# A change to a kernel

A Trainium2 kernel in Tile. Each change is traced through the code before it is run; then its result is given, and at the end why.

## The inputs

From the reference program:

~~~python
D_MODEL = 2048
BATCH = 1
SEQ = 256
DEPTH = 1
HEAD_DIM = 128
NSA_HEADS = 8
NSA_KV_HEADS = 2
NSA_GROUP = NSA_HEADS // NSA_KV_HEADS
CMP_BLOCK = 32
CMP_STRIDE = 16
CMP_HIDDEN = 256
SEL_BLOCK = 64
SEL_TOP = 8
WINDOW = 512
MLA_HEADS = 8
MLA_Q_RANK = 384
MLA_KV_RANK = 256
MLA_NOPE_DIM = 128
MLA_ROPE_DIM = 64
MLA_V_DIM = 128
ROPE_THETA = 10000.0
D_FF = 5632
Q_BLOCK = 128
EPS = 1e-6
NEG = -1e30
FORCE_SCORE = 1e4
NSA_WIDTH = NSA_HEADS * HEAD_DIM
MLA_WIDTH = MLA_HEADS * MLA_V_DIM
MIX_WIDTH = NSA_WIDTH + MLA_WIDTH
NSA_KV_WIDTH = NSA_KV_HEADS * HEAD_DIM
MLA_QK_DIM = MLA_NOPE_DIM + MLA_ROPE_DIM
IN_SPLITS = (NSA_WIDTH,) + (NSA_KV_WIDTH,) * 6 + (NSA_HEADS * 3, MLA_Q_RANK, MLA_KV_RANK, MLA_ROPE_DIM)
IN_DIM = sum(IN_SPLITS)
kernel_name = "hybrid_nsa_mla_macaron_layer"
~~~

The reference program's inputs, by name, type and shape:

~~~text
x: float32 [1, 256, 2048]
ffn1_norm: float32 [1, 2048]
ffn1_w_gate: float32 [1, 2048, 5632]
ffn1_w_up: float32 [1, 2048, 5632]
ffn1_w_down: float32 [1, 5632, 2048]
mix_norm: float32 [1, 2048]
w_in: float32 [1, 2048, 3288]
nsa_q_norm: float32 [1, 128]
nsa_k_norm: float32 [1, 3, 128]
nsa_cmp_pos_k: float32 [1, 32, 128]
nsa_cmp_w1_k: float32 [1, 4096, 256]
nsa_cmp_w2_k: float32 [1, 256, 128]
nsa_cmp_pos_v: float32 [1, 32, 128]
nsa_cmp_w1_v: float32 [1, 4096, 256]
nsa_cmp_w2_v: float32 [1, 256, 128]
mla_q_a_norm: float32 [1, 384]
mla_w_uq: float32 [1, 384, 1536]
mla_kv_a_norm: float32 [1, 256]
mla_w_ukv: float32 [1, 256, 2048]
mla_q_norm: float32 [1, 192]
mla_k_norm: float32 [1, 192]
out_norm_nsa: float32 [1, 1024]
out_norm_mla: float32 [1, 1024]
w_out: float32 [1, 2048, 2048]
ffn2_norm: float32 [1, 2048]
ffn2_w_gate: float32 [1, 2048, 5632]
ffn2_w_up: float32 [1, 2048, 5632]
ffn2_w_down: float32 [1, 5632, 2048]
~~~

## The kernel

This version passes the check below. Parts that the changes do not touch are left out, as marked.

~~~python
from contextlib import ExitStack
import numpy as np
import concourse.bass as bass
from concourse import mybir
F32 = mybir.dt.float32
F32R = mybir.dt.float32r
I32 = mybir.dt.int32
AF = mybir.ActivationFunctionType
ALU = mybir.AluOpType
PSUM = bass.MemoryType.PSUM
P = 128
T = 256
D = 2048
C = D // P
FF = 5632
NF = FF // P
CH = 11
NCH = NF // CH
EPS = 1e-6
BIG = -1e30
RAW, SPLIT, ACC = 4, 4, 4
NEVER = 1e9
G_FFN1, G_MIX, G_FFN2 = 0, 16, 32
G_ONSA, G_OMLA, G_CKV, G_CQ = 48, 56, 64, 66
G_NQ, G_NK, G_MQ, G_MK = 69, 70, 73, 74
NPAR = 75
def _layout(inp):
    f = {k: np.asarray(v)[0] for k, v in inp.items()}
    o = {}
    def cols(v, n):
        return v.reshape(n, P).T
    o["x"] = f["x"].T.reshape(C, P, T).transpose(1, 0, 2)
    o["par"] = np.concatenate(
        [cols(f["ffn1_norm"], 16), cols(f["mix_norm"], 16), cols(f["ffn2_norm"], 16),
         cols(f["out_norm_nsa"], 8), cols(f["out_norm_mla"], 8), cols(f["mla_kv_a_norm"], 2),
         cols(f["mla_q_a_norm"], 3), cols(f["nsa_q_norm"], 1), f["nsa_k_norm"].T,
         cols(f["mla_q_norm"][:P], 1), cols(f["mla_k_norm"][:P], 1)], axis=1)
    o["rgain"] = np.stack([np.broadcast_to(f[n][P:], (P, 64)) for n in ("mla_q_norm", "mla_k_norm")], axis=1)
    w = np.stack([f["ffn1_w_gate"][:, :2 * P], f["ffn1_w_up"][:, :2 * P]], axis=1)
    o["first"] = w.reshape(4, 4, P, 2, 2, P).transpose(0, 2, 1, 4, 3, 5).reshape(4, P, 4 * 4 * P)
    for n in ("ffn1", "ffn2"):
        for m in ("gate", "up"):
            w = f[f"{n}_w_{m}"]
            o[f"{n}_{m}"] = w.reshape(C, P, NF, P).transpose(2, 1, 0, 3).reshape(NF, P, C * P)
        w = f[f"{n}_w_down"]
        o[f"{n}_down"] = w.reshape(NCH, CH, P, C, P).transpose(0, 3, 2, 1, 4).reshape(NCH, C, P, CH * P)
    w = f["w_in"]
    def rows4(lo, hi):
        return w[:, lo:hi].reshape(4, 4, P, hi - lo).transpose(0, 2, 1, 3).reshape(4, P, 4 * (hi - lo))
    o["w_q"] = np.stack([rows4(0, 512), rows4(512, 1024)])
    o["w_cmp"] = w[:, 1024:1536].reshape(C, P, 4, P).transpose(2, 1, 0, 3).reshape(4, P, C * P)
    o["w_sel"] = rows4(1536, 2048)
    o["w_win"] = rows4(2048, 2560)
    o["w_gcq"] = rows4(2560, 2968)
    o["w_ckv"] = rows4(2968, 3288)
    for n in "kv":
        o[f"w1{n}"] = f[f"nsa_cmp_w1_{n}"].reshape(4, 8, P, 256).transpose(0, 2, 1, 3).reshape(4, P, 8 * 256)
        o[f"w2{n}"] = f[f"nsa_cmp_w2_{n}"].reshape(2, P, P).transpose(1, 0, 2)
    o["pos"] = np.stack([f["nsa_cmp_pos_k"].T, f["nsa_cmp_pos_v"].T], axis=1)
    o["w_uq"] = f["mla_w_uq"].reshape(3, P, 4, 384).transpose(2, 1, 0, 3).reshape(4, P, 3 * 384)
    o["w_ukv"] = f["mla_w_ukv"].reshape(2, P, 4, 512).transpose(2, 1, 0, 3).reshape(4, P, 2 * 512)
    o["w_out"] = f["w_out"].reshape(2, 8, P, 8, 256).transpose(0, 3, 2, 1, 4).reshape(2, 8, P, 8 * 256)
    o["ident"] = np.eye(P, dtype=np.float32)
    o["fold"] = np.concatenate([np.eye(64), np.eye(64)]).astype(np.float32)
    i = np.arange(P)[:, None]
    j = np.arange(T)[None, :]
    ok0, ok1 = j[:, :P] <= i, j <= i + P
    dist = np.concatenate([np.where(ok0, j[:, :P] - i, 0), np.where(ok1, j - i - P, 0)], axis=1)
    okay = np.concatenate([ok0, ok1], axis=1)
    slopes = 2.0 ** (-np.arange(1, 9, dtype=np.float32))
    o["mask"] = np.where(okay, 0.0, BIG).astype(np.float32)
    o["alibi"] = np.where(okay[None], slopes[:, None, None] * dist[None], BIG).astype(np.float32)
    n = np.arange(32)
    t = np.arange(T)
    okc = (n[None, :] < 15) & (n[None, :] * 16 + 31 <= t[:, None])
    bc = np.where(okc[:, None, :], -slopes[None, :, None] * (t[:, None] - (n * 16 + 15.5)[None, :])[:, None, :], BIG)
    o["alibi_c"] = bc.reshape(2, P, 2, 4, 32).transpose(1, 2, 0, 3, 4).astype(np.float32)
    o["okc"] = (t >= 31).reshape(2, P).T.astype(np.float32)
    inv = np.float32(10000.0) ** (-np.arange(32, dtype=np.float32) / np.float32(32))
    ang = t.astype(np.float32)[:, None] * inv[None, :]
    cs = np.stack([np.cos(ang), np.sin(ang)], axis=1).astype(np.float32)
    o["rot"] = np.concatenate([cs, cs], axis=2).reshape(2, P, 2, 64).transpose(1, 2, 0, 3)
    return {k: np.ascontiguousarray(v) for k, v in o.items()}
def _emit(tc, a, out, phases=("ffn1", "mix", "ffn2"), dbg=None):
    with ExitStack() as es:
        es.enter_context(tc.manual_schedule())
        _Layer(tc, a, out, es, phases, dbg).run()
class _Engine:
    def __init__(self, layer, eng, cost):
        self.layer, self.eng, self.cost, self.clk = layer, eng, cost, 0.0
    def __getattr__(self, name):
        f = getattr(self.eng, name)
        def call(*args, **kw):
            r = f(*args, **kw)
            aps = [x for x in args if isinstance(x, bass.AP)]
            ins = aps[1:] + [v for k, v in kw.items() if k not in ("out", "accum_out") and isinstance(v, bass.AP)]
            out = kw["out"] if "out" in kw else aps[0]
            n = 1
# ... lines 99 to 104 left out
            for x in ins:
                l.seen[x.tensor.name] = self.clk + 0.1
            if "accum_out" in kw:
                self.clk += 0.06
                l.wrote(kw["accum_out"], self.clk + 0.2)
            return r
        setattr(self, name, call)
        return call
class _Layer:
    def __init__(self, tc, a, out, es, phases, dbg):
        self.tc, self.nc, self.a, self.out, self.phases = tc, tc.nc, a, out, phases
        self.es = es
        self.cp = es.enter_context(tc.tile_pool(name="cp", bufs=1))
        self.wp = es.enter_context(tc.tile_pool(name="wp", bufs=1))
        self.sp = es.enter_context(tc.tile_pool(name="sp", bufs=1))
        self.ps = es.enter_context(tc.tile_pool(name="ps", bufs=1, space=PSUM))
        self.live, self.n_sq, self.dma, self.ev, self.side, self.times, self.seen, self.used = 0, 0, 0.0, {}, [], {}, {}, {}
        self.pe = _Engine(self, tc.nc.tensor, None)
        self.S = _Engine(self, tc.nc.scalar, lambda name, n: 0.07 + n * 0.000833)
        self.V = _Engine(self, tc.nc.vector, lambda name, n: 0.07 + n * 0.00104)
        self.G = _Engine(self, tc.nc.gpsimd, lambda name, n: 0.28 + n * 0.002)
    def span(self, ap):
        step, lo = ap.ap[0][0], ap.offset
        lo = lo % step if step else lo
        return lo, lo + sum(s * (n - 1) for s, n in ap.ap[1:]) + 1
    def wrote(self, ap, t):
        d = self.times.setdefault(ap.tensor.name, {})
        d[self.span(ap)] = t
    def when(self, ap):
        lo, hi = self.span(ap)
        return max((t for (a, b), t in self.times.get(ap.tensor.name, {}).items() if a < hi and lo < b), default=0.0)
    def mark(self, key, *aps):
        self.ev[key] = max([self.pe.clk] + [self.when(x) for x in aps])
    def at(self, *keys):
        return lambda: max(self.ev.get(k, NEVER) for k in keys)
    def fresh(self, *aps):
        return max(self.when(x) for x in aps)
    def room(self, n):
        return lambda: 0.0 if self.live + n <= ACC else NEVER
    def spawn(self, gen, last=False):
        self.side.insert(len(self.side) if last else 0, [0.0, gen])
    def weave(self, x, y, n=2):
        todo = [x, y]
        while todo:
            g = todo.pop(0)
            to = self.n_used + n
            while self.n_used < to:
                w = next(g, StopIteration)
                if w is StopIteration:
                    g = None
                    break
                yield w
            if g is not None:
                todo.append(g)
    def go(self, dense, until=None):
        dense, hold = list(dense), 0.0
        def due(w):
            return w() if callable(w) else w
        def step(gen):
            w = next(gen, StopIteration)
            return 0.0 if w is None else w
        while dense or (self.side if until is None else until not in self.ev):
            now = self.pe.clk
            while self.half and self.when(self.half[0][1]) <= now:
                self.finish()
            while self.arrived() <= now:
                self.ahead()
            for t in self.side:
                if due(t[0]) <= now:
                    t[0] = step(t[1])
                    if t[0] is StopIteration:
                        self.side.remove(t)
                    break
            else:
                if dense and due(hold) <= now:
                    hold = step(dense[0])
                    if hold is StopIteration:
                        dense.pop(0)
                        hold = 0.0
                else:
                    self.pe.clk = min([due(t[0]) for t in self.side] + ([due(hold)] if dense else [])
                                      + [self.when(x[1]) for x in self.half[:1]] + [self.arrived()])
                    assert self.pe.clk < NEVER, "nothing can go on"
    def bank(self, tag, bufs):
        t = self.ps.tile([P, 512], F32, name=f"ps_{tag}", tag=tag, bufs=bufs)
        self.used.setdefault(tag, []).append(t.tensor.name)
        return t
    def slot(self, tag="t", n=1, bufs=2):
        u = self.used.get(tag, [])[-bufs:]
        return max([self.seen.get(x, 0.0) for x in u[:max(0, len(u) + n - bufs)]], default=0.0)
    def acc(self):
        self.live += 1
        return self.bank("acc", ACC)
    def mm(self, out, l, r, start, stop):
        n = 1
        for s in r.shape[1:]:
            n *= s
        self.pe_time(n / 2400 if r.dtype == F32R else max(n, 64) / 600, l, r, out)
        self.nc.tensor.matmul(out, l, r, start=start, stop=stop)
    def pe_time(self, t, l, r, out):
        self.pe.clk = max(self.pe.clk, self.when(l), self.when(r)) + t + 0.0025
        self.wrote(out, self.pe.clk + 0.2)
    def turn(self, out, src, ident=None):
        self.pe_time(0.107, src, src, out)
        self.nc.tensor.transpose(out, src, self.ident if ident is None else ident)
    def mm3(self, out, L, R, start, stop):
        self.mm(out, L[0], R[0], start, False)
        self.mm(out, L[0], R[1], False, False)
        self.mm(out, L[1], R[0], False, stop)
    def mm2(self, out, L, R, start, stop):
        self.mm(out, L[0], R, start, False)
        self.mm(out[:, 0], L[1], R[:, 0], False, stop)
    def split(self, hi, lo, src, gain=None):
        nc = self.nc
        if gain is None:
            self.S.copy(hi, src)
            self.V.tensor_sub(lo, src, hi.bitcast(F32))
        else:
            self.S.activation(hi, src, AF.Copy, scale=gain)
            self.V.scalar_tensor_tensor(lo, src, gain, hi.bitcast(F32), op0=ALU.mult, op1=ALU.subtract)
    def rsqrt(self, y, v, tag, shape):
        V, G = self.V, self.G
        t = self.sp.tile(shape, F32, name="nw_t", tag=f"nw_{tag}")
        V.tensor_scalar(y.bitcast(I32), v.bitcast(I32), 1, None, op0=ALU.logical_shift_right)
        V.tensor_scalar(y.bitcast(I32), y.bitcast(I32), -1.0, float(0x5F3759DF), op0=ALU.mult, op1=ALU.add)
        G.tensor_scalar(v, v, -0.5, None, op0=ALU.mult)
        for _ in range(3):
            G.tensor_mul(t, y, y)
            G.tensor_mul(t, t, v)
            G.tensor_scalar(t, t, 1.5, None, op0=ALU.add)
            G.tensor_mul(y, y, t)
    def weights(self):
        a = self.a
        seq, self.pairs = [], set()
        H = C // 2 * P
        def ffn(n):
            for k in range(NCH):
                for i in range(CH):
                    if n == "ffn1" and k == 0 and i < 2:
                        seq.extend((a["first"][2 * i + q], [512, 512, 1024] if i + q == 0 else [1024, 1024])
                                   for q in range(2))
                        continue
                    for m in ("gate", "up"):
                        seq.append((a[f"{n}_{m}"][k * CH + i], [H, H]))
                self.pairs.add(len(seq))
                for d in range(C):
                    seq.append((a[f"{n}_down"][k, d], [6 * P, 5 * P]))
        def rows(x, w):
            for i in range(4):
                seq.append((x[i], [2 * w, 2 * w]))
        if "ffn1" in self.phases:
            ffn("ffn1")
        if "mix" in self.phases:
            rows(a["w_cmp"], 512)
            for x, y in (("w_sel", "w1k"), ("w_win", "w1v")):
                for i in range(4):
                    seq.append((a[x][i], [1024, 1024]))
                    seq.append((a[y][i], [1024, 1024]))
            rows(a["w_q"][0], 512)
            rows(a["w_gcq"], 408)
            rows(a["w_ckv"], 320)
            rows(a["w_q"][1], 512)
            for i in range(4):
                seq.append((a["w_uq"][i], [768, 384]))
                seq.append((a["w_ukv"][i], [1024]))
            for h in range(2):
                for i in range(8):
                    seq.append((a["w_out"][h, i], [1024, 1024]))
        if "ffn2" in self.phases:
            ffn("ffn2")
        self.seq = seq
        self.parts = [(r, sum(s[:i]), n, i + 1 == len(s)) for r, (_, s) in enumerate(seq) for i, n in enumerate(s)]
        at = 0
        while at < len(self.parts):
            if seq[self.parts[at][0]][1] == [6 * P, 5 * P] and self.parts[at][0] in self.pairs:
                p = self.parts[at:at + 6]
                self.parts[at:at + 6] = p[0::2] + p[1::2]
                at += 5
            at += 1
        self.raw, self.done, self.before, self.half = {}, {}, {}, []
        self.n_load = self.n_split = self.n_used = 0
    def fetch(self, out, src, free=0.0):
        self.nc.sync.dma_start(out, src)
        n = 1
        for x in out.shape:
            n *= x
        self.dma = max(self.dma, max(free, self.pe.clk) + 1.5) + n * 4 / 360e3
        self.wrote(out, self.dma + 0.1)
    def load(self, free=0.0):
        if self.n_load < len(self.seq):
            ap, s = self.seq[self.n_load]
            t = self.wp.tile([P, 2048], F32, name="raw", tag="raw", bufs=RAW)
            self.raw[self.n_load] = t
            if self.n_load:
                self.fetch(t[:, :sum(s)], ap, free)
            self.n_load += 1
    def arrived(self):
        if self.n_split >= min(self.n_used + SPLIT, len(self.parts)):
            return NEVER
        r, lo, n, _ = self.parts[self.n_split]
        return self.when(self.raw[r][:, lo:lo + n]) if r in self.raw else NEVER
    def ahead(self):
        r, lo, n, last = self.parts[self.n_split]
        if self.n_split in self.before:
            self.before.pop(self.n_split)()
        hi_t = self.wp.tile([P, 1024], F32R, name="w_hi", tag="w_hi", bufs=SPLIT)
        lo_t = self.wp.tile([P, 1024], F32R, name="w_lo", tag="w_lo", bufs=SPLIT)
        hi, lw, raw = hi_t[:, :n], lo_t[:, :n], self.raw[r][:, lo:lo + n]
        self.S.copy(hi, raw)
        self.done[self.n_split] = (hi, lw)
        self.half.append((self.n_split, hi, lw, raw, last))
        self.n_split += 1
    def finish(self):
        _, hi, lw, raw, last = self.half.pop(0)
        self.V.tensor_sub(lw, raw, hi.bitcast(F32))
        if last:
            self.load(self.V.clk)
    def take(self, inner):
        while self.n_split <= self.n_used:
            self.ahead()
        while self.half and self.half[0][0] <= self.n_used:
            self.finish()
        w = self.done.pop(self.n_used)
        self.n_used += 1
        return [t.rearrange("p (k n) -> p k n", n=inner) for t in w]
    def norm_chunk(self, h, c, gain, ssq):
        g, x = self.par[:, gain + c:gain + c + 1], self.xT[:, c]
        yield self.fresh(x)
        self.S.activation(h[:, c, 0], x, AF.Copy, scale=g)
        s = ssq
        if ssq is not None:
            if c:
                s = yield from self.scratch()
            self.S.activation(s, x, AF.Square)
            yield self.fresh(s)
        self.V.scalar_tensor_tensor(h[:, c, 1], x, g, h[:, c, 0].bitcast(F32), op0=ALU.mult, op1=ALU.subtract)
        if s is not ssq:
            self.V.tensor_add(ssq, ssq, s)
            self.n_sq -= 1
    def scratch(self):
        yield lambda: 0.0 if self.n_sq < 2 else NEVER
        self.n_sq += 1
        return self.sp.tile([P, T], F32, name="sq", tag="sq", bufs=2)
    def square(self, ssq, src, first):
        nc = self.nc
        if first:
            self.S.activation(ssq, src, AF.Square)
        else:
            s = self.sp.tile([P, T], F32, name="sq", tag="sq", bufs=2)
            self.S.activation(s, src, AF.Square)
            self.V.tensor_add(ssq, ssq, s)
    def spread(self, ssq, n, key):
        yield self.fresh(ssq)
        yield self.slot()
        p = self.bank("t", 2)
        for tb in range(2):
            self.mm(p[:, tb:tb + 1], ssq[:, tb * P:tb * P + P], self.ones, True, True)
        v = self.sp.tile([P, 2], F32, name="rc_v", tag="rc_v")
        self.V.tensor_scalar(v, p[:, 0:2], 1.0 / n, EPS, op0=ALU.mult, op1=ALU.add)
        self.rc = self.cp.tile([P, 2], F32, name="rc", tag="rc" + key)
        self.rsqrt(self.rc, v, "b", [P, 2])
        yield self.fresh(self.rc)
        yield self.slot()
        p = self.bank("t", 2)
        for tb in range(2):
            self.turn(p[:, tb * P:tb * P + P], self.rc[:, tb:tb + 1].to_broadcast([P, P]))
        r = self.cp.tile([P, T], F32, name="rb", tag="rbB" if key in ("m", "o1") else "rbA")
        self.S.copy(r, p[:, :T])
        self.rb = r
        self.mark("rb" + key)
    def new_h(self):
        return self.cp.tile([P, C, 2, T], F32R, name="h", tag="h")
    def new_ssq(self):
        return self.cp.tile([P, T], F32, name="ssq", tag="ssq")
    def ffn(self, h, ssq, after, first):
        nc = self.nc
        key = "f1" if first else "f2"
        def swish(ap, p, act, k, i):
            n = k * CH + i
            yield self.at("rb" + key, *([("act", key, n - 2)] if n > 1 else []))
            g, u, t, w = (ap.tile([P, T], F32, name=f"ff_{n}", tag=f"ff_{n}", bufs=2) for n in "gutw")
            self.S.copy(t, p[0][:, 1])
            self.S.copy(w, p[1][:, 1])
            yield self.fresh(t, w)
            self.V.tensor_add(g, p[0][:, 0], t)
            self.V.tensor_add(u, p[1][:, 0], w)
            if p[0].tensor.name not in extra:
                self.live -= 2
            self.V.tensor_mul(g, g, self.rb)
            self.V.tensor_mul(u, u, self.rb)
            self.S.activation(t, g, AF.Tanh, scale=0.5)
            yield self.fresh(t)
            self.V.scalar_tensor_tensor(g, t, 1.0, g, op0=ALU.add, op1=ALU.mult)
            self.V.tensor_mul(u, g, u)
            self.S.copy(act[:, i, 0], u)
            yield self.fresh(act[:, i, 0])
            self.V.tensor_sub(act[:, i, 1], u, act[:, i, 0].bitcast(F32))
            self.mark(("act", key, n))
        extra = set()
        def pair(spare=False):
            p = self.bank("s", 2) if spare else self.acc()
            if spare:
                extra.add(p.tensor.name)
            return p.rearrange("p (a t) -> p a t", a=2)
        def added(p, d, last):
            for b in range(2):
                self.V.scalar_tensor_tensor(self.xT[:, d], p[:, b], 0.25, self.xT[:, d], op0=ALU.mult, op1=ALU.add)
            self.live -= 1
            if last:
                yield from after(d)
            yield
        def squares():
            for c in range(C):
                yield self.fresh(self.xT[:, c])
                if c == 0:
                    self.G.tensor_mul(ssq, self.xT[:, c], self.xT[:, c])
                else:
                    s = self.sp.tile([P, T], F32, name="sq", tag="sq", bufs=2)
                    self.G.tensor_mul(s, self.xT[:, c], self.xT[:, c])
                    self.G.tensor_add(ssq, ssq, s)
            yield from self.spread(ssq, D, key)
        if first:
            self.spawn(squares())
        def dense(ap):
            for k in range(NCH):
                act = ap.tile([P, CH, 2, T], F32R, name="act", tag="act", bufs=2)
                for i in range(CH):
                    if first and k == 0 and i < 2:
                        if i == 1:
                            continue
                        p = [pair() for _ in range(4)]
                        c = 0
                        while c < C:
                            w = self.take(P)
                            for j in range(w[0].shape[1] // 4):
                                for b in range(4):
                                    self.mm2(p[b], [x[:, 4 * j + b] for x in w], h[:, c], c == 0, c == C - 1)
                                c += 1
                            if c == C:
                                for b in range(2):
                                    self.spawn(swish(ap, p[2 * b:2 * b + 2], act, k, b))
                            yield
                        continue
                    spare = first and k == 0 and i == 2
                    if not spare:
                        yield self.room(2)
                    p = [pair(spare) for _ in range(2)]
                    for m in range(2):
                        for half in range(2):
                            w = self.take(P)
                            for c in range(8):
                                cc = half * 8 + c
                                self.mm2(p[m], [x[:, c] for x in w], h[:, cc], cc == 0, cc == C - 1)
                            if not first and k + i + m + half == 0:
                                self.spawn(self.spread(ssq, D, key))
                            yield
                    self.spawn(swish(ap, p, act, k, i))
                acc = {}
                first3 = [(d, lo, n) for lo, n in ((0, 6), (6, 5)) for d in range(3)]
                for d, lo, n in first3 + [(d, lo, n) for d in range(3, C) for lo, n in ((0, 6), (6, 5))]:
                    if lo == 0:
                        yield self.room(1)
                        acc[d] = pair()
                    w = self.take(P)
                    for f in range(n):
                        if d == 0:
                            yield self.at(("act", key, k * CH + lo + f))
                        self.mm2(acc[d], [x[:, f] for x in w], act[:, lo + f], lo + f == 0, lo + f == CH - 1)
                    yield
                    if lo:
                        self.spawn(added(acc.pop(d), d, k == NCH - 1))
        with self.tc.tile_pool(name="act", bufs=1) as ap:
            self.go([dense(ap)])
    def mix(self, h, ssq, after):
        nc, sp, a = self.nc, self.sp, self.a
        V, S, G = self.V, self.S, self.G
        par = self.par
        mm, turn = self.mm, self.turn
        with self.tc.tile_pool(name="mx", bufs=1) as mx, ExitStack() as early, ExitStack() as lately:
            pool = [mx, early.enter_context(self.tc.tile_pool(name="ea", bufs=1))]
            def const(name, shape, where=0):
                t = pool[where].tile(shape, F32, name=name, tag=name)
                nc.sync.dma_start(t, a[name])
                return t
            def tile(shape, name, tag=None, bufs=1, dt=F32):
                return pool[0].tile(shape, dt, name=name, tag=tag or name, bufs=bufs)
            def brief(shape, name, tag=None, bufs=1, dt=F32):
                return pool[1].tile(shape, dt, name=name, tag=tag or name, bufs=bufs)
            def square_sum(out, src, n, scale=1.0):
                junk = sp.tile([P, 384], F32, name="junk", tag="junk")
                S.activation(junk[:, :n], src, AF.Square, scale=scale, accum_out=out)
            pos = const("pos", [P, 2, 32], 1)
            okc = const("okc", [P, 2])
            rot = const("rot", [P, 2, 2, 64])
            rgain = const("rgain", [P, 2, 64])
            fold = const("fold", [P, 64], 1)
            w2 = [const(f"w2{n}", [P, 2, P], 1) for n in "kv"]
            ct = brief([P, 4, T], "ct")
            nsa = tile([P, 16, T], "nsa")
            vv = nsa[:, 0:4].rearrange("p (a b) d -> p a b d", a=2)
# ... lines 505 to 516 left out
            def tokens(n, then):
                yield self.room(2)
                p = [self.acc(), self.acc()]
                for q in range(8):
# ... lines 521 to 527 left out
                    yield
                self.spawn(then(p))
            def cmp_in():
                for i in range(4):
                    yield self.room(1)
                    p = self.acc().rearrange("p (a t) -> p a t", a=2)
                    for half in range(2):
                        w = self.take(P)
                        for c in range(8):
                            cc = half * 8 + c
                            self.mm2(p, [x[:, c] for x in w], h[:, cc], cc == 0, cc == C - 1)
                        if i + half == 0:
                            self.spawn(self.spread(ssq, D, "m"))
                        yield
                    self.spawn(cmp_evict(i, p))
            def cmp_evict(i, p):
                yield self.at("rbm")
                t = yield from self.scratch()
                S.copy(t, p[:, 1])
                yield self.fresh(t)
                V.tensor_add(t, p[:, 0], t)
                self.live -= 1
                V.tensor_mul(ct[:, i], t, self.rb)
                self.n_sq -= 1
                if i % 2 == 1:
                    self.mark(f"ct{i // 2}")
            b = tile([P, 32, 2, 2, 32], "bsp", "mha", dt=F32R)
            blocks = b.rearrange("p j a g n -> p j (a g n)")
            G.memset(b.bitcast(F32), 0.0)
            def windows(kv):
                yield self.at(f"ct{kv}")
                f = brief([P, 2, 32, 15], "blk", bufs=2)
                for g in range(2):
                    row = ct[:, 2 * kv + g]
                    win = bass.AP(tensor=row.tensor, offset=row.offset, ap=[row.ap[0], [1, 32], [16, 15]])
                    V.tensor_add(f[:, g], win, pos[:, kv][:, :, None].to_broadcast([P, 32, 15]))
                if kv:
                    yield self.at("hk")
                for g in range(2):
                    S.copy(b[:, :, 0, g, :15], f[:, g])
                yield self.fresh(b[:, :, 0])
                for g in range(2):
                    V.tensor_sub(b[:, :, 1, g, :15], f[:, g], b[:, :, 0, g, :15].bitcast(F32))
                self.mark(f"blk{kv}", b)
            def hidden(kv):
                yield self.at(f"blk{kv}")
                yield self.room(1)
                p = self.acc()[:, :256]
# ... lines 576 to 583 left out
                S.copy(e, p)
                self.live -= 1
                if kv == 0:
                    self.mark("hk")
                self.spawn((finish_v if kv else finish_k)(e))
            def gelu(e):
                yield self.fresh(e)
# ... lines 591 to 600 left out
                yield self.fresh(y)
                S.activation(y, y, AF.Tanh, scale=float(np.sqrt(2.0 / np.pi)))
                yield self.fresh(y)
                V.scalar_tensor_tensor(y, y, 1.0, x, op0=ALU.add, op1=ALU.mult)
                yield self.fresh(y)
                return y
            def finish_k(e):
                hk = yield from gelu(e)
                yield self.slot()
                pk = self.bank("t", 2)[:64, :P]
# ... lines 611 to 616 left out
                junk = sp.tile([P, 384], F32, name="junk", tag="junk")
                S.activation(junk[:64, :P], kc[:64], AF.Square, accum_out=kcs[:64])
                yield self.fresh(kcs)
                V.tensor_scalar(kcs[:64], kcs[:64], 1.0 / P, EPS, op0=ALU.mult, op1=ALU.add)
# ... lines 621 to 629 left out
            def finish_v(e):
                hv = yield from gelu(e)
                hvr = brief([P, 2, 2, 4, 32], "hvr")
                V.tensor_copy(hvr, hv.rearrange("p b (g n) -> p b g n", g=2)[:, :, :, None, :].to_broadcast([P, 2, 2, 4, 32]))
                yield self.fresh(hvr)
                yield self.slot()
                pv = self.bank("t", 2)[:, :256].rearrange("p (g d) -> p g d", g=2)
                for g in range(2):
                    for b in range(2):
                        mm(pv[:, g], hvr[:, b, g].rearrange("p r n -> p (r n)"), w2[1][:, b], b == 0, b == 1)
                S.activation(vcR, pv, AF.Copy, scale=0.5)
                self.mark("vcR", vcR)
# ... lines 642 to 749 left out
            def up_q(i):
                yield self.at("cT", "late")
                yield self.room(2)
                p = yield from self.up(cT, 2, 3, 384)
                self.spawn(up_q_end(i, p))
            def up_k(i):
                yield self.room(2)
                p = yield from self.up(cT, 0, 2, 512)
                self.spawn(up_k_end(i, p))
            def arrays():
                if not mla:
                    m = self.cp.tile([P, 32, T], F32, name="mla", tag="h")
                    mla["v"] = m[:, 0:8].rearrange("p (a h) (b d) -> p a (h b) d", a=2, b=2)
                    mla["kT"], mla["qT"], mla["kr"], mla["qr"] = m[:, 8:16], m[:, 16:24], m[:, 24:28], m[:, 28:32]
            def up_turn(src, rope, i, dst, dst_r, g):
                pt = self.bank("t", 2).rearrange("p (h t) -> p h t", h=2)
                for j in range(2):
# ... lines 767 to 826 left out
            pool[1] = lately.enter_context(self.tc.tile_pool(name="la", bufs=1))
            self.mark("late")
            cn = brief([P, 2, 5, P], "cn")
            oss = [self.cp.tile([P, T], F32, name=f"oss{i}", tag=f"oss{i}") for i in range(2)]
            HALF = ((0, 128), (128, 256))
# ... lines 832 to 860 left out
            def soft(e, z, m, mode, lo, n, tb, s, bias):
                V.tensor_tensor_reduce(out=e[:, lo:lo + n], in0=s, in1=bias[:, lo:lo + n], scale=-1.0, scalar=3e38,
                                       op0=ALU.add, op1=ALU.min, accum_out=m[:, tb, mode:mode + 1])
                S.activation(e[:, lo:lo + n], e[:, lo:lo + n], AF.Exp, scale=-1.0, bias=m[:, tb, mode:mode + 1],
                             accum_out=z[:, tb, mode:mode + 1])
            def flip(e):
                yield self.slot()
                pt = self.bank("t", 2)[:, :384]
                for i in range(3):
                    turn(pt[:, i * P:i * P + P], e[:, i * P:i * P + P])
                w = brief([P, 384], "p_t", bufs=4)
                S.copy(w, pt)
                return w
            def weigh(po, w, v, first, last):
                mm(po, v(0), w[:, :T], first, False)
                mm(po[:, P:], v(1), w[:, T:], False, last)
            def gather(po, kb, gain, ss, first):
                mh = mhs[kb // 8][:, kb % 8]
                S.activation(mh[:, 0], po, AF.Copy, scale=par[:, gain:gain + 1])
                s = ss
                if not first:
                    s = sp.tile([P, T], F32, name="sq", tag="sq", bufs=2)
                S.activation(s, po, AF.Square)
                V.scalar_tensor_tensor(mh[:, 1], po, par[:, gain:gain + 1], mh[:, 0].bitcast(F32),
                                       op0=ALU.mult, op1=ALU.subtract)
                if not first:
                    V.tensor_add(ss, ss, s)
            biases = {}
            def bias(hd):
                if hd <= 8:
                    biases[hd] = t = brief([P, 384], "bias", bufs=2)
                    nc.sync.dma_start(t, a["alibi"][hd] if hd < 8 else a["mask"])
            def nsa_head(hd):
# ... lines 894 to 921 left out
                yield self.fresh(*w)
                yield self.at(f"pc{g}", "vcR")
                if mhs[0] is None:
                    mhs[0] = tile([P, 8, 2, T], "mha", dt=F32R)
                yield self.slot()
# ... lines 927 to 930 left out
                gather(po, hd, G_ONSA + hd, oss[0], hd == 0)
                self.mark(f"o{hd}", mhs[0][:, hd])
            def mla_head(hd):
                i, j = divmod(hd, 2)
                H = hd + 8
                yield self.at(f"qT{i}", f"kT{i}", f"s{H - 1}", f"f{H - 2}")
                vm, kTm, qTm, kTr, qTr = (mla[n] for n in ("v", "kT", "qT", "kr", "qr"))
                rows = slice(64 * j, 64 * j + 64)
# ... lines 939 to 947 left out
                for tb, (lo, n) in enumerate(HALF):
                    soft(e, z, m, 0, lo, n, tb, s[:, lo:lo + n], biases[8])
                self.mark(f"s{H}")
                yield self.fresh(z)
                V.reciprocal(z[:, :, 0], z[:, :, 0])
                for tb, (lo, n) in enumerate(HALF):
                    V.tensor_scalar(e[:, lo:lo + n], e[:, lo:lo + n], z[:, tb, 0:1], None, op0=ALU.mult)
                yield self.fresh(e)
                yield self.at(f"o{H - 2}")
                w = yield from flip(e)
                self.mark(f"f{H}")
                yield self.fresh(w)
                yield self.at("o7")
                if mhs[1] is None:
                    mhs[1] = tile([P, 8, 2, T], "mhb", "nsa", dt=F32R)
                yield self.slot()
                po = self.bank("t", 2)[:, :T]
                weigh(po, w, lambda tb: vm[:, tb, hd], True, True)
                gather(po, H, G_OMLA + hd, oss[1], hd == 0)
                self.mark(f"o{H}", mhs[1][:, hd])
            ro = [None, None]
            def out_norm(half):
                yield self.at(f"o{8 * half + 7}")
                yield from self.spread(oss[half], 1024, f"o{half}")
                ro[half] = self.rb
            def project(half):
                yield self.at(f"o{8 * half + 7}")
                for i in range(8):
                    yield self.room(2)
                    ps = [self.acc()[:, :T], self.acc()[:, :T]]
                    for q in range(2):
                        w = self.take(256)
                        for b in range(2):
                            for k in range(4):
                                mh = mhs[half][:, 4 * q + k]
                                self.mm3(ps[b], [x[:, k, b * P:b * P + P] for x in w],
                                         (mh[:, 0], mh[:, 1]), q + k == 0, q == 1 and k == 3)
                        yield
                    self.spawn(projected(half, i, ps))
            def projected(half, i, ps):
                yield self.at(f"rbo{half}")
                for b in range(2):
                    d = 2 * i + b
                    t = sp.tile([P, T], F32, name="y", tag="y", bufs=2)
                    V.tensor_mul(t, ps[b], ro[half])
                    self.live -= 1
                    V.tensor_add(self.xT[:, d], self.xT[:, d], t)
                    if half == 1:
                        yield from after(d)
            bias(0)
            for g in range(2):
                self.spawn(cmp_heads(g), True)
            for hd in range(8):
                self.spawn(nsa_head(hd), True)
            for hd in range(8):
                self.spawn(mla_head(hd), True)
            for half in range(2):
                self.spawn(out_norm(half), True)
            ups = []
            for i in range(4):
# ... lines 1008 to 1023 left out
    def rope(self, out, src, gain, rot, tile, heads):
        V = self.V
        sh = [P, 2, heads, 64]
        g = tile(sh, "ro_g")
        c = tile(sh, "ro_c")
        V.tensor_mul(g, src, gain[:, None, None, :].to_broadcast(sh))
        V.tensor_mul(c, g, rot[:, 0][:, :, None, :].to_broadcast(sh))
        V.tensor_mul(g, g, rot[:, 1][:, :, None, :].to_broadcast(sh))
        V.tensor_sub(out[:, :, :, :32], c[:, :, :, :32], g[:, :, :, 32:])
        V.tensor_add(out[:, :, :, 32:], c[:, :, :, 32:], g[:, :, :, :32])
    def run(self):
        nc, a = self.nc, self.a
        self.weights()
        self.xT = self.cp.tile([P, C, T], F32, name="xT")
        self.par = self.cp.tile([P, NPAR], F32, name="par")
        self.ident = self.cp.tile([P, P], F32, name="ident")
        self.ones = self.cp.tile([P, 1], F32, name="ones")
        self.V.memset(self.ones, 1.0)
        self.S.activation(self.ones, self.ones, AF.Copy)
        gains = {"ffn1": G_FFN1, "mix": G_MIX, "ffn2": G_FFN2}
        ph = list(self.phases)
        h, ssq = self.new_h(), self.new_ssq()
        self.fetch(self.par, a["par"])
        self.load()
        c = q = 0
        while c < C:
            n = 1 if c < 2 else 2
            self.fetch(self.xT[:, c:c + n], a["x"][:, c:c + n])
            lo, w = sum(self.seq[0][1][:q]), self.seq[0][1]
            if q < len(w):
                self.fetch(self.raw[0][:, lo:lo + w[q]], self.seq[0][0][:, lo:lo + w[q]])
            elif q % 2:
                self.load()
            def norm(c=c, n=n):
                for i in range(c, c + n):
                    for _ in self.norm_chunk(h, i, gains[ph[0]], None if ph[0] == "ffn1" else ssq):
                        pass
            if ph[0] == "ffn1":
                self.before[q] = norm
            else:
                norm()
            c += n
            q += 1
        while self.n_load < RAW:
            self.load()
        nc.sync.dma_start(self.ident, a["ident"])
        for n, name in enumerate(ph):
            nxt = {}
            def after(d, nxt=nxt, n=n):
                if n + 1 < len(ph):
                    if d == 0:
                        nxt["h"], nxt["ssq"] = self.new_h(), self.new_ssq()
                    yield from self.norm_chunk(nxt["h"], d, gains[ph[n + 1]], nxt["ssq"])
                elif d % 2 == 1:
                    nc.sync.dma_start(self.out[:, d - 1:d + 1], self.xT[:, d - 1:d + 1])
            if name == "mix":
                self.mix(h, ssq, after)
            else:
                self.ffn(h, ssq, after, name == "ffn1")
            if nxt:
                h, ssq = nxt["h"], nxt["ssq"]
def kernel(**inputs):
    import concourse.bacc as bacc
    import concourse.tile as tile
    from concourse.bass_utils import run_bass_kernel_spmd
    arrays = _layout(inputs)
    nc = bacc.Bacc("TRN2", target_bir_lowering=False, num_devices=1)
    aps = {k: nc.dram_tensor(f"in_{k}", v.shape, mybir.dt.from_np(v.dtype), kind="ExternalInput").ap()
           for k, v in arrays.items()}
    out = nc.dram_tensor("out_0_dram", (P, C, T), F32, kind="ExternalOutput").ap()
# ... lines 1094 to 1096 left out
    y = r.results[0]["out_0_dram"]
    return np.ascontiguousarray(y.transpose(1, 0, 2).reshape(D, T).T)[None]
~~~

## The check

Each version is built for the chip and then run in the instruction-level simulator with its race detector on. The run must end, and the outputs must be finite and agree with the reference within bounds. A version can fail by a data race, a semaphore race, a deadlock, NaN or inf, wrong values, a read of memory that it has not written, or a refusal by the build. The simulator fills memory that was never written with NaN and refuses most reads of bytes that still belong to an earlier tile. Tile gives a tile its slot at its first write; tiles of one tag take their slots in the order in which the code first writes them, while other ready work may be reordered; a deadlock over slots is found when the kernel is built.

## Change 1, to the kernel above

~~~diff
--- before.py
+++ after.py
@@ -36,9 +36,9 @@
          cols(f["mla_q_a_norm"], 3), cols(f["nsa_q_norm"], 1), f["nsa_k_norm"].T,
          cols(f["mla_q_norm"][:P], 1), cols(f["mla_k_norm"][:P], 1)], axis=1)
     o["rgain"] = np.stack([np.broadcast_to(f[n][P:], (P, 64)) for n in ("mla_q_norm", "mla_k_norm")], axis=1)
-    w = np.stack([f["ffn1_w_gate"][:, :2 * P], f["ffn1_w_up"][:, :2 * P]], axis=1)
-    o["first"] = w.reshape(4, 4, P, 2, 2, P).transpose(0, 2, 1, 4, 3, 5).reshape(4, P, 4 * 4 * P)
     for n in ("ffn1", "ffn2"):
+        w = np.stack([f[f"{n}_w_gate"][:, :2 * P], f[f"{n}_w_up"][:, :2 * P]], axis=1)
+        o[f"{n}_first"] = w.reshape(4, 4, P, 2, 2, P).transpose(0, 2, 1, 4, 3, 5).reshape(4, P, 4 * 4 * P)
         for m in ("gate", "up"):
             w = f[f"{n}_w_{m}"]
             o[f"{n}_{m}"] = w.reshape(C, P, NF, P).transpose(2, 1, 0, 3).reshape(NF, P, C * P)
@@ -118,7 +118,7 @@
         self.wp = es.enter_context(tc.tile_pool(name="wp", bufs=1))
         self.sp = es.enter_context(tc.tile_pool(name="sp", bufs=1))
         self.ps = es.enter_context(tc.tile_pool(name="ps", bufs=1, space=PSUM))
-        self.live, self.n_sq, self.dma, self.ev, self.side, self.times, self.seen, self.used = 0, 0, 0.0, {}, [], {}, {}, {}
+        self.sum_of, self.live, self.n_sq, self.dma, self.ev, self.side, self.times, self.seen, self.used = None, 0, 0, 0.0, {}, [], {}, {}, {}
         self.pe = _Engine(self, tc.nc.tensor, None)
         self.S = _Engine(self, tc.nc.scalar, lambda name, n: 0.07 + n * 0.000833)
         self.V = _Engine(self, tc.nc.vector, lambda name, n: 0.07 + n * 0.00104)
@@ -240,8 +240,8 @@
         def ffn(n):
             for k in range(NCH):
                 for i in range(CH):
-                    if n == "ffn1" and k == 0 and i < 2:
-                        seq.extend((a["first"][2 * i + q], [512, 512, 1024] if i + q == 0 else [1024, 1024])
+                    if k == 0 and i < 2:
+                        seq.extend((a[f"{n}_first"][2 * i + q], [1024, 1024] if seq else [512, 512, 1024])
                                    for q in range(2))
                         continue
                     for m in ("gate", "up"):
@@ -331,28 +331,20 @@
         g, x = self.par[:, gain + c:gain + c + 1], self.xT[:, c]
         yield self.fresh(x)
         self.S.activation(h[:, c, 0], x, AF.Copy, scale=g)
-        s = ssq
         if ssq is not None:
-            if c:
-                s = yield from self.scratch()
-            self.S.activation(s, x, AF.Square)
-            yield self.fresh(s)
+            self.add_square(ssq, x)
         self.V.scalar_tensor_tensor(h[:, c, 1], x, g, h[:, c, 0].bitcast(F32), op0=ALU.mult, op1=ALU.subtract)
-        if s is not ssq:
-            self.V.tensor_add(ssq, ssq, s)
-            self.n_sq -= 1
+    def add_square(self, ssq, x):
+        first = self.sum_of is not ssq
+        self.sum_of = ssq
+        s = ssq if first else self.sp.tile([P, T], F32, name="sqp", tag="sqp")
+        self.G.tensor_mul(s, x, x)
+        if not first:
+            self.G.tensor_add(ssq, ssq, s)
     def scratch(self):
         yield lambda: 0.0 if self.n_sq < 2 else NEVER
         self.n_sq += 1
         return self.sp.tile([P, T], F32, name="sq", tag="sq", bufs=2)
-    def square(self, ssq, src, first):
-        nc = self.nc
-        if first:
-            self.S.activation(ssq, src, AF.Square)
-        else:
-            s = self.sp.tile([P, T], F32, name="sq", tag="sq", bufs=2)
-            self.S.activation(s, src, AF.Square)
-            self.V.tensor_add(ssq, ssq, s)
     def spread(self, ssq, n, key):
         yield self.fresh(ssq)
         yield self.slot()
@@ -416,12 +408,7 @@
         def squares():
             for c in range(C):
                 yield self.fresh(self.xT[:, c])
-                if c == 0:
-                    self.G.tensor_mul(ssq, self.xT[:, c], self.xT[:, c])
-                else:
-                    s = self.sp.tile([P, T], F32, name="sq", tag="sq", bufs=2)
-                    self.G.tensor_mul(s, self.xT[:, c], self.xT[:, c])
-                    self.G.tensor_add(ssq, ssq, s)
+                self.add_square(ssq, self.xT[:, c])
             yield from self.spread(ssq, D, key)
         if first:
             self.spawn(squares())
@@ -429,7 +416,7 @@
             for k in range(NCH):
                 act = ap.tile([P, CH, 2, T], F32R, name="act", tag="act", bufs=2)
                 for i in range(CH):
-                    if first and k == 0 and i < 2:
+                    if k == 0 and i < 2:
                         if i == 1:
                             continue
                         p = [pair() for _ in range(4)]
@@ -441,11 +428,13 @@
                                     self.mm2(p[b], [x[:, 4 * j + b] for x in w], h[:, c], c == 0, c == C - 1)
                                 c += 1
                             if c == C:
+                                if not first:
+                                    self.spawn(self.spread(ssq, D, key))
                                 for b in range(2):
                                     self.spawn(swish(ap, p[2 * b:2 * b + 2], act, k, b))
                             yield
                         continue
-                    spare = first and k == 0 and i == 2
+                    spare = k == 0 and i == 2
                     if not spare:
                         yield self.room(2)
                     p = [pair(spare) for _ in range(2)]
@@ -455,8 +444,6 @@
                             for c in range(8):
                                 cc = half * 8 + c
                                 self.mm2(p[m], [x[:, c] for x in w], h[:, cc], cc == 0, cc == C - 1)
-                            if not first and k + i + m + half == 0:
-                                self.spawn(self.spread(ssq, D, key))
                             yield
                     self.spawn(swish(ap, p, act, k, i))
                 acc = {}
@@ -988,7 +975,7 @@
                 yield self.at(f"rbo{half}")
                 for b in range(2):
                     d = 2 * i + b
-                    t = sp.tile([P, T], F32, name="y", tag="y", bufs=2)
+                    t = sp.tile([P, T], F32, name="y", tag="sq", bufs=2)
                     V.tensor_mul(t, ps[b], ro[half])
                     self.live -= 1
                     V.tensor_add(self.xT[:, d], self.xT[:, d], t)
@@ -1071,7 +1058,7 @@
             nxt = {}
             def after(d, nxt=nxt, n=n):
                 if n + 1 < len(ph):
-                    if d == 0:
+                    if not nxt:
                         nxt["h"], nxt["ssq"] = self.new_h(), self.new_ssq()
                     yield from self.norm_chunk(nxt["h"], d, gains[ph[n + 1]], nxt["ssq"])
                 elif d % 2 == 1:
~~~

### Trace

1. The hunks, in order.
- `_layout`: `first` becomes `ffn1_first` and `ffn2_first`, each of shape [4, 128, 2048].
- `__init__`: adds `self.sum_of = None`.
- `weights`: both FFNs take the interleaved layout for `k == 0, i < 2`; part sizes now depend on `seq`.
- `norm_chunk`: squares move from ScalarE/VectorE to `add_square` on GpSimd; new tag `sqp` (bufs 1); `square` removed.
- `squares`: calls `add_square`.
- `dense`: ffn2 takes four `acc` banks at once; `spread` (tag `t`) is spawned at `c == C`; the spare `s` banks are used in ffn2; the old spawn is removed.
- `projected`: tile `y` moves to tag `sq` (bufs 2).
- `after`: `h` and `ssq` are allocated on the first call instead of at `d == 0`.

2. Do the part sizes still match the takes? `[1024, 1024] if seq else [512, 512, 1024]` is evaluated inside a generator that `seq.extend` consumes item by item, appending as it goes. For ffn1, i=0: q=0 sees an empty list and gives [512, 512, 1024]; q=1 sees one entry and gives [1024, 1024]. This equals the old result. For ffn2 all four entries are [1024, 1024]: 8 parts, each `w[0].shape[1] // 4` = 8 // 4 = 2 chunks, 16 = C in total. Index `4 * j + b` runs 0..7 within 8 blocks. Entry counts per k are unchanged (4 entries for two i), so `self.pairs` indices hold.

3. Layout for ffn2: same reshape on `ffn2_w_gate`/`ffn2_w_up`, [2048, 2, 256], giving b = (column block, gate/up). `swish(ap, p[2*b:2*b+2], act, k, b)` gets gate then up of block b. No printed line still names `a["first"]`; `run` uses `self.seq[0]`.

4. `add_square`: is the first call per `ssq` detected? `first = self.sum_of is not ssq`. ffn1's `squares` runs c=0 (overwrite) to c=15 (add) and ends before `rbf1` is marked, hence before any `added`. Each later phase gets a new tile object from `new_ssq`, and `sum_of` keeps the old one alive, so the identity test is true exactly once. All operands are SBUF fp32 (`xT`, `ssq`, `sqp`), so GpSimd's lack of a PSUM port is not touched. The `sqp` tile is written and read in one call with no yield, so one slot suffices. The Trainium skill's "GPSIMD Engine Reference" warns that consecutive Pool instructions do not order the cores; here multiply and add are elementwise on [128, 256], and Tile adds the waits between them.

5. Slot of `ssq` (bufs 1): the new tile's first write is the GpSimd multiply; the previous tile's last reader is the matmul in `spread`, emitted early in the previous phase. No cycle arises there.

6. Removed waits: `norm_chunk` loses `scratch()` and `yield self.fresh(s)`, with the matching `n_sq` increment and decrement both gone. `cmp_evict` keeps its balanced pair. These yields shape emission order only.

7. Tag `sq`, two slots, with `y` added. `t` is written by `V.tensor_mul` and read by `V.tensor_add` with no yield between. `gather` is likewise atomic. The only printed holder across a yield is `cmp_evict`, whose `ct` marks precede `blk`, `vcR`, `o7` and so `project(0)`. Shape, dtype and bufs equal the other `sq` tiles. SBUF: `y` frees 2 × 1024 B per partition, `sqp` adds 1024 B; a net drop.

8. Does `if not nxt` allocate too early? `nxt` is a fresh dict per phase. `spawn` inserts at the front, so a later generator can overtake. In `added`, before the first yield come the `xT` adds and entry into `after(d)`, which allocates and then yields `fresh(x)`. For ffn1 all `h` readers (gate/up matmuls) are emitted before any down step of the last trip, k == NCH - 1, the only trip whose `added` calls `after`. In mix, `after` runs only under `rbo1`, after `o15`, so the `mla` tile of tag `h` has no reader left. Whichever d arrives first allocates; every `ssq` chunk is summed once in any order.

9. Several `projected(1, i)` can be pending at `rbo1`: at most two, since `room(2)` with ACC = 4 blocks a third. The later one allocates `nxt`; the earlier reuses it. The old KeyError risk is closed by this hunk.

10. ffn2's `p = [pair() for _ in range(4)]` has no `room(4)` in front. Are four `acc` slots free? Each `projected` does `self.live -= 1` after its read of `ps[b]`. `ffn` ends on `self.go([dense(ap)])`, which drains side work. The final `go` of `mix` is left out. `h` for ffn2 is read from `nxt` after `mix` returns, and the `mx` pool closes there while `projected` is the writer of all 16 chunks; the old ffn2 already read `h[:, 0..15]` in its first matmuls with no wait on events, so the printed code requires those chunks emitted by then. Chunk d is emitted after the read of its `ps[b]`, so all `acc` tiles have their readers emitted and `live` is 0. It rises to 4.

11. `spread` for f2 is spawned after all 64 `mm2` calls. It is inserted first, the two `swish` in front of it; these wait on `rbf2`, which is NEVER until marked, so `spread` steps. `rb` uses tag `rbA`, last held by `ro[0]`, whose readers in `projected(0, ·)` are emitted. `ssq` is complete by step 10. On TensorE the `spread` matmuls follow the group matmuls and need only `ssq` and a `t` bank.

12. i=2 in ffn2: `pair(True)` twice takes the two `s` slots, last used in attention (those lines are left out), all before `o15`. `live` stays 4. The emission cannot stall: i=2 needs no room; i=3 waits on `room(2)`, met once `swish` 0 or 1 drops `live` to 2. `swish` n=2 waits on `("act","f2",0)` and skips the decrement through `extra`. PSUM total stays 4 + 2 + 2 = 8 banks; each group opens with `start` true on its own bank.

13. Is `extra` safe? It is per `ffn` call and holds only `ps_s` tile names, so `acc` pairs still decrement. `ff_*` tiles (bufs 2): swish 0 and 1 hold two sets, swish 2 waits until 0 is done. Last trip, k=3, i=10, n=43: the path is unchanged, and output DMAs follow odd d as before.

14. Numerics: squares in fp32 on GpSimd instead of the ScalarE table, with a possibly different summation order; both lie far inside any bound.

15. Weighing: no certain fault emerged. The riskiest new access is ffn2's four unguarded `acc` allocations, closed by `self.live -= 1` following each `ps[b]` read ahead of `after(d)`. Next is the shared `sq` tag, closed by write and read without a yield. Residual risk is a slot deadlock from shifted emission order in left-out lines. The forecast is a pass.

Verdict before the run: it passes the check (chance of passing: 82 in 100).

### Result

The version read memory that it had not written, or went out of bounds.

~~~text
RuntimeError: Attempt to read data for sbuf tensor ct_7019 (id: 1011) accessed memory that's potentially conflicting with
  - ff_t_6240 (line 377, 
~~~

## Trying a fix

The message is cut. It says that a read of `ct_7019` (id 1011) meets bytes of `ff_t_6240`, whose line is 377, so part of `ct` was read unwritten. `windows(0)` waits only for `ct0`, which `cmp_evict(1)` marks alone. `spawn` puts later evictions in front. The change adds up `ssq` with two GpSimd calls per later chunk, each modelled at about 0.79, so `rbm` likely comes after several evictions are pending. `cmp_evict(1)` can then finish before `cmp_evict(0)`, and `windows(0)` reads `ct[:, 0]` without its write. `ct1` has the same slip with evictions 3 and 2. As long as `windows(kv)` waits for one mark alone, that mark must imply the writes of both its rows. Chaining the evictions gives this and keeps both key names for any left-out user; GpSimd sums stay.

~~~diff
--- before.py
+++ after.py
@@ -529,5 +529,5 @@
                     self.spawn(cmp_evict(i, p))
             def cmp_evict(i, p):
-                yield self.at("rbm")
+                yield self.at("rbm", *([("ct", i - 1)] if i else []))
                 t = yield from self.scratch()
                 S.copy(t, p[:, 1])
@@ -536,4 +536,5 @@
                 self.live -= 1
                 V.tensor_mul(ct[:, i], t, self.rb)
+                self.mark(("ct", i))
                 self.n_sq -= 1
                 if i % 2 == 1:
~~~

Eviction i now starts only after eviction i - 1 has emitted its write, so `ct0` and `ct1` each follow both of their rows. Eviction 0 needs only `rbm` and a scratch slot, and a waiting eviction holds no scratch slot, so the chain closes no cycle. Four live banks drain in order. No tile or byte is added. The remaining risk is another late-`ssq` ordering fault in left-out lines or in ffn2; a pass is likelier. Chance of passing: 82 in 100.

The patched version passed the check.

The pass confirms that ordering the evictions removes the early read; it does not measure when `rbm` came, and the patched version was not run on a chip. The patch cures the fault but orders more than needed: eviction 2 also waits for eviction 1, though they belong to different pairs, so evictions no longer interleave. A wait in `windows` for both of its rows would need no chain.

## Why change 1 failed

The rule comes from the code and the check: a mark vouches only for writes emitted before it, and a read emitted before its write gets the earlier tile's bytes.

The lines at fault also stand in the earlier passing kernel, where only modelled timing protected them. The change likely delayed `rbm` (its time was not printed). For 256 elements a later chunk of `ssq` is now modelled at 2 × 0.792 = 1.584 on GpSimd, against 0.283 + 0.336 = 0.619 on ScalarE and VectorE before.

A chip would be harmed too. The read in `windows` and the write in `cmp_evict` are both VectorE instructions, and the Trainium skill's "PSUM — Partial Sum Buffer" states that this engine's queue is strict FIFO, so stale data would be read.

The trace in hindsight. Step 6 closed with "These yields shape emission order only." That is true as worded, but the step treated emission order as unable to affect correctness. Here the marks and the modelled clocks decide whether a write is emitted before its read.

Step 7 relied on `cmp_evict`, "whose `ct` marks precede `blk`". It did not check that `if i % 2 == 1` leaves evictions 0 and 2 without a mark, so the chain of marks it cites covers only the odd evictions.

Step 8 held the needed fact, "a later generator can overtake", but applied it only to `after`. No step followed the new producer of `ssq` through `spread(ssq, D, "m")` to `"rbm"` and its waiters.

The printed lines show the hazard, but whether it fires depends on clock arithmetic that is partly left out, and the lines that spawn `windows` are left out too. Step 15 placed the residual risk in a slot deadlock in left-out lines, while the fault was an early read in printed lines. The recounts in steps 2, 11 and 12 hold. The patched version's pass shows no second fault that the check can find behind the first.

To carry over. When a change shifts modelled times, as by moving work to another engine, in a kernel whose emission order follows modelled clocks, follow each shifted event to all generators that wait on it. Check that the marks a reader waits for together cover each row it touches, also when those generators resume newest first.
